# A change to a kernel

A Trainium2 kernel in raw Bass. Each change is traced through the code before it is run; then its result is given, and at the end why.

## The inputs

From the reference program:

~~~python
D_MODEL = 1024
BATCH = 1
SEQ = 256
DEPTH = 1
D_MIX = D_MODEL
D_LRU = D_MIX // 2
D_ATTN = D_MIX - D_LRU
N_LRU_BLOCKS = 8
LRU_BLOCK = D_LRU // N_LRU_BLOCKS
CONV_WIDTH = 4
LRU_C = 8.0
N_HEADS = 8
HEAD_DIM = D_ATTN // N_HEADS
MOBA_BLOCK = 256
MOBA_TOPK = 3
Q_CHUNK = 32
REL_BUCKETS = 32
REL_MAX_DIST = 128
N_GROUPS = 4
EXPERTS_PER_GROUP = 8
N_EXPERTS = N_GROUPS * EXPERTS_PER_GROUP
EXPERT_TOPK = 2
D_EXPERT = 256
MOE_ROWS = 128
LN_EPS = 1e-5
DEEPNORM_ALPHA = (2.0 * DEPTH) ** 0.25
DEEPNORM_BETA = (8.0 * DEPTH) ** -0.25
N_MOD = 6
D_IN_PROJ = 2 * D_LRU + 3 * D_ATTN
DEPTH_2 = 4
N_MIXERS = 3
N_SUB = 3
NORM_EPS = 1e-6
D_FF = 2816
MACARON_W = 0.5
N_A = (DEPTH_2 + 2) // 3
N_B = (DEPTH_2 + 1) // 3
N_C = DEPTH_2 // 3
N_A_VRES = max(N_A - 1, 0)
RW_HEAD = 64
RW_HEADS = D_MODEL // RW_HEAD
RW_DECAY_LORA = max(32, int(round(1.8 * D_MODEL ** 0.5 / 32)) * 32)
RW_AAA_LORA = max(32, int(round(1.8 * D_MODEL ** 0.5 / 32)) * 32)
RW_GN_EPS = 64e-5
MB_GROUPS = 8
def setup_inputs(seed=0):
    out = dict(first_inputs(seed))
    for name, value in second_inputs(seed + 1).items():
        if name != "x":
            out[name + "_2"] = value
    return out
def setup_inputs(seed=0):
    import zlib
    import numpy as np
    out = dict(_drawn_inputs(seed))
    spreads = {}
    factors = {'b_ada': 3.141,
     'conv_b': 7.651,
     'w_gate_a': 2.778,
     'b_gate_a': 8.0,
     'b_gate_x': 8.0,
     'norm_lru_g': 8.0,
     'norm_attn_g': 8.0,
     'b_router_group': 8.0,
     'b_router_expert': 26.595,
     'rw_w1_2': 8.0,
     'rw_w2_2': 8.0,
     'rw_a0_2': 6.151,
     'rw_k_k_2': 3.685,
     'rw_k_a_2': 3.339,
     'rw_ln_w_2': 5.434,
     'rw_ln_b_2': 8.0,
     'rw_v0_2': 64.0,
     'rw_v1_2': 21.52,
     'mb_conv_b_2': 7.457,
     'mb_D_2': 3.614,
     'mb_norm_g_2': 4.056,
     'sw_q_norm_2': 8.0,
     'sw_k_norm_2': 8.0,
     'sw_sinks_2': 64.0,
     'rw_v2_2': 8.0}
    for name, (base, spread) in spreads.items():
        noise = np.random.default_rng([zlib.crc32(name.encode()), seed]).standard_normal(out[name].shape)
        drawn = base * np.exp(spread * noise) if base else spread * noise
        out[name] = jnp.asarray(drawn.astype(out[name].dtype))
    for name, factor in factors.items():
        out[name] = (out[name] * factor).astype(out[name].dtype)
    return out
~~~

## The kernel

This version passes the check below. Parts that the changes do not touch are left out, as marked.

~~~python
from contextlib import ExitStack
import numpy as np
import concourse.bass as bass
from concourse import mybir
P = 128
SEQ = 256
D = 1024
KC = D // P
D_LRU, D_ATTN = 512, 512
HEADS_A, HEAD = 8, 64
REL_BUCKETS, REL_MAX_DIST = 32, 128
N_GROUPS, PER_GROUP = 4, 8
# ... lines 13 to 39 left out
def rows_padded(w):
    out = np.zeros((P, w.shape[1]), w.dtype)
# ... lines 42 to 104 left out
def weight_arrays(inp):
# ... lines 106 to 114 left out
    for key in ("gate_a", "gate_x"):
        w = np.zeros((P, D_LRU // P, P), np.float32)
# ... lines 117 to 169 left out
def column_array(inp):
    place, total = column_plan()
    out = np.zeros((P, total), np.float32)
# ... lines 173 to 203 left out
def const_plan():
    sizes = [("ident", P), ("ones", P), ("heads", P), ("below", HALF), ("above", LEVELS * HALF), ("strict", HALF), ("eye", HALF),
             ("causal", 2 * P), ("zeros", P), ("slide", 2 * RW_HEADS - 2),
# ... lines 207 to 212 left out
def const_array():
    place, total = const_plan()
    out = np.zeros((P, total), np.float32)
# ... lines 216 to 231 left out
    slide = np.zeros((P, 2 * RW_HEADS - 2))
# ... lines 233 to 235 left out
    band = np.zeros((P, 2, SEQ), np.float32)
# ... lines 237 to 246 left out
    hot = np.zeros((REL_BUCKETS + 1, 2 * SEQ), np.float32)
# ... lines 248 to 254 left out
        self.before = 0
# ... lines 256 to 261 left out
class Core:
    def __init__(self, nc, stream, cols_dram, consts_dram, place, fill):
# ... lines 264 to 287 left out
        self.zeros = nc.alloc_sbuf_tensor("zeros_split", [P, 4 * P], mybir.dt.float32r)
# ... lines 289 to 292 left out
        self.psum = nc.alloc_psum_tensor("banks", [P, 8, 512], F32)
# ... lines 294 to 301 left out
    def weight_slots(self, i):
        return [self.bufs_split[:, i, 0:D], self.bufs_split[:, i, D:2 * D], self.w_spare[:]]
    def const(self, name):
        at, n = const_plan()[0][name]
        return self.consts[:, at:at + n]
    def load_const(self, sync, name, dst):
        at, n = const_plan()[0][name]
        s = self.event("constant_loaded")
        sync.dma_start(dst, self.consts_dram[:, at:at + n]).then_inc(s.sem, s.count(16))
        sync.wait_ge(s.sem, s.made)
    def col(self, name):
        at, n = column_plan()[0][name]
        return self.cols[:, at:at + n]
    def event(self, name):
        if name not in self.names:
            self.names[name] = Event(self.nc, name)
        return self.names[name]
    def end_stage(self):
        for s in self.names.values():
            s.before = s.made
    def load_ahead(self, sync, upto_key, upto=0, after=None):
        if upto_key:
            upto = min(len(self.fill), self.place[upto_key][0] + SLOTS)
        for u in range(self.loaded_units, upto):
            if u >= SLOTS:
                sync.wait_ge(self.freed.sem, u - SLOTS + 1)
            n = self.fill[u]
            sync.dma_start(self.ring[:, u % SLOTS, 0:n], self.stream[u, :, 0:n])\
                .then_inc(self.loaded[u % SLOTS].sem, self.loaded[u % SLOTS].count(16))
            if after:
                after(u - SLOTS)
        self.loaded_units = max(self.loaded_units, upto)
    def weights(self, pe, key):
        unit, at, n, _ = self.place[key]
        pe.wait_ge(self.loaded[unit % SLOTS].sem, 16 * (unit // SLOTS + 1))
        return self.ring[:, unit % SLOTS, at:at + n]
    def used(self, pe, key, instruction, done=None):
        last_of_unit = self.place[key][3]
        if done:
            instruction.then_inc(done.sem, done.count(1))
            if last_of_unit:
                pe.wait_ge(done.sem, done.made)
                pe.nop().then_inc(self.freed.sem, self.freed.count(1))
        elif last_of_unit:
            instruction.then_inc(self.freed.sem, self.freed.count(1))
    def project(self, pe, key, rhs, out, done=None, kcs=KC, m=P, arrived=None):
        w = self.weights(pe, key).rearrange("p (k m) -> p k m", k=kcs)
        for k in range(kcs):
            if arrived:
                pe.wait_ge(arrived.sem, arrived.at(k + 1))
            last = pe.matmul(out, w[:, k, :], rhs(k), start=(k == 0), stop=(k == kcs - 1))
        self.used(pe, key, last, done)
def weight_high(core, act, b, key, slots, done):
    high = core.event("w_high")
    unit, at, n, _ = core.place[key]
    act.wait_ge(core.loaded[unit % SLOTS].sem, 16 * (unit // SLOTS + 1))
    if b >= len(slots):
        act.wait_ge(done.sem, done.at(b - len(slots) + 1))
    act.activation(slots[b % len(slots)], core.ring[:, unit % SLOTS, at:at + n], ACT.Copy).then_inc(high.sem, high.count(1))
def weight_low(core, dve, b, key, slots):
    high, low = core.event("w_high"), core.event("w_low")
    unit, at, n, _ = core.place[key]
    dve.wait_ge(high.sem, high.at(b + 1))
    dve.tensor_tensor(core.ring_split[unit % SLOTS][:, at:at + n], core.ring[:, unit % SLOTS, at:at + n],
                      slots[b % len(slots)].bitcast(F32), ALU.subtract).then_inc(low.sem, low.count(1))
def weight_parts(core, b, key, slots, kcs=KC):
    unit, at, n, _ = core.place[key]
    return [w.rearrange("p (k m) -> p k m", k=kcs) for w in (slots[b % len(slots)], core.ring_split[unit % SLOTS][:, at:at + n])]
def three_products(pe, out, w, x, start, stop):
    (w_high, w_low), (x_high, x_low) = w, x
    pe.matmul(out, w_high, x_high, start=start, stop=False, skip_group_check=True)
    pe.matmul(out, w_high, x_low, start=False, stop=False, skip_group_check=True)
    return pe.matmul(out, w_low, x_high, start=False, stop=stop, skip_group_check=True)
def project_split(core, pe, b, key, slots, x, out, done, kcs=KC):
    low = core.event("w_low")
    w = weight_parts(core, b, key, slots, kcs)
    pe.wait_ge(low.sem, low.at(b + 1))
    for k in range(kcs):
        last = three_products(pe, out, [part[:, k, :] for part in w], [part[:, k, :] for part in x], k == 0, k == kcs - 1)
    core.used(pe, key, last, done)
# ... lines 382 to 388 stand in the diff
            pe.wait_ge(arrived.sem, arrived.at(k // per + 1))
        for b in range(2):
            last = three_products(pe, bank[:, b * SEQ:(b + 1) * SEQ], [part[:, k, :] for part in w[b]], [part[:, k, :] for part in x],
                                  False, k == kcs - 1)
            if k == kcs - 1:
                core.used(pe, keys[b], last, done)
def split_low(core, dve, out, rows, high, shift, c, arrived, lowered):
    dve.wait_ge(arrived.sem, arrived.at(c + 1))
    dve.scalar_tensor_tensor(out[:, c, :], rows[:, c, :], shift[:, c:c + 1], high[:, c, :].bitcast(F32), ALU.add, ALU.subtract)\
        .then_inc(lowered.sem, lowered.count(1))
def chain(core, eng, name):
    s = core.event(f"{name}_step")
    def link(instruction):
        instruction.then_inc(s.sem, s.count(1))
        eng.wait_ge(s.sem, s.made)
        return instruction
    return link
def setup_stage(core, x_in):
    with core.nc.Block() as block:
        @block.sync
        def _(sync):
            s = core.event("setup_loaded")
            sync.dma_start(core.consts[:], core.consts_dram[:, 0:const_plan()[0]["band"][0]]).then_inc(s.sem, s.count(16))
            sync.dma_start(core.cols[:], core.cols_dram).then_inc(s.sem, s.count(16))
            sync.dma_start(core.x[:], x_in.rearrange("(c p) t -> p c t", p=P)).then_inc(s.sem, s.count(16))
            sync.wait_ge(s.sem, s.at(48))
    core.end_stage()
def store_stage(core, out):
    with core.nc.Block() as block:
        @block.sync
        def _(sync):
            s = core.event("stored")
            sync.dma_start(out.rearrange("(c p) t -> p c t", p=P), core.x[:]).then_inc(s.sem, s.count(16))
            sync.wait_ge(s.sem, s.at(16))
    core.end_stage()
def ada_quarter(core, dve, q, slot, c_row, into):
    done = core.event("ada_step")
    w = slot[:, q * D:(q + 1) * D]
    dve.tensor_tensor_reduce(w, w, c_row, 1.0, 0.0, ALU.mult, ALU.add, into).then_inc(done.sem, 1)
FIRST_HALVES, SECOND_HALVES = 4, 4
def first_ada_stage(core, cent, squares):
    slots = [core.bufs[:, 4 + 2 * q:6 + 2 * q, :].rearrange("p b n -> p (b n)") for q in range(3)]
    c_row = core.bufs[:, 3, D:2 * D]
    table = core.small[:, 0:HEADS_A]
    rows = [core.bufs[:, q, :] for q in range(2)]
    buckets = core.bufs[:, 2, 0:2 * SEQ]
    bank = lambda h: core.psum[:, 4 + h % 4, :]
    with core.nc.Block() as block:
        summed, mean_spread, centered, squared, square_sums, root_spread = (core.event(n) for n in (
            "x_summed", "x_spread", "centered", "squared", "square_sum", "spread"))
        c_loaded, silu_ready, step = core.event("c_loaded"), core.event("c_silu"), core.event("ada_step")
        loaded = [core.event(f"ada_loaded{q}") for q in range(3)]
        table_ready, buckets_loaded, distances, copied, stored = (
            core.event(n) for n in ("table", "buckets_loaded", "distances", "rows_copied", "rows_stored"))
        @block.sync
        def _(sync):
            sync.dma_start(c_row, core.c_rows[0:1, :].to_broadcast([P, D])).then_inc(c_loaded.sem, c_loaded.count(16))
            at, n = const_plan()[0]["buckets"]
            sync.dma_start(buckets, core.consts_dram[:, at:at + n]).then_inc(buckets_loaded.sem, buckets_loaded.count(16))
            sync.wait_ge(table_ready.sem, table_ready.at(1))
            sync.dma_start(table[0:REL_BUCKETS, :], core.rel_bias).then_inc(table_ready.sem, table_ready.count(16))
            for k in range(FIRST_HALVES):
                if k >= 3:
                    sync.wait_ge(step.sem, step.at(4 * (k - 2)))
                sync.dma_start(slots[k % 3], core.ada[k, :, :]).then_inc(loaded[k % 3].sem, loaded[k % 3].count(16))
            for q in range(2):
                sync.wait_ge(copied.sem, copied.at(4 * q + 4))
                sync.dma_start(core.scratch[:, 4 * q:4 * q + 4, :], rows[q].rearrange("p (h j) -> p h j", h=4))\
                    .then_inc(stored.sem, stored.count(16))
            core.load_ahead(sync, None, SLOTS - 1)
            sync.wait_ge(stored.sem, stored.at(32))
        @block.scalar
        def _(act):
            act.wait_ge(c_loaded.sem, c_loaded.at(16))
            act.activation(c_row, c_row, ACT.Silu).then_inc(silu_ready.sem, silu_ready.count(1))
            act.activation(core.zeros[:].rearrange("p (a t) -> p a t", t=P), core.const("zeros").unsqueeze(1).to_broadcast([P, 4, P]), ACT.Copy)
            center_on_scalar(core, act, cent, squares, centered, squared)
            root_of_tokens(core, act)
            for h in range(HEADS_A):
                act.wait_ge(distances.sem, distances.at(h + 1))
                act.activation(rows[h // 4][:, (h % 4) * 512:(h % 4 + 1) * 512], bank(h), ACT.Copy)\
                    .then_inc(copied.sem, copied.count(1))
        @block.tensor
        def _(pe):
            meaned, inverse = core.event("token_mean"), core.event("inverse")
            token_sums(core, pe, core.x, 0, None, summed)
            pe.wait_ge(meaned.sem, meaned.at(1))
            spread_tokens(core, pe, 0, MEAN_BANK, mean_spread)
            token_sums(core, pe, squares, 0, squared, square_sums, per=2)
            pe.wait_ge(inverse.sem, inverse.at(1))
            spread_tokens(core, pe, 2, ROOT_BANK, root_spread)
            pe.wait_ge(table_ready.sem, table_ready.at(17))
            pe.wait_ge(buckets_loaded.sem, buckets_loaded.at(16))
            for h in range(HEADS_A):
                if h >= 4:
                    pe.wait_ge(copied.sem, copied.at(h - 3))
                pe.matmul(bank(h), table[0:REL_BUCKETS + 1, h:h + 1].to_broadcast([REL_BUCKETS + 1, P]),
                          buckets[0:REL_BUCKETS + 1, :], start=True, stop=True).then_inc(distances.sem, distances.count(1))
        @block.vector
        def _(dve):
            dve.memset(table[0:REL_BUCKETS + 1, :], 1.0).then_inc(table_ready.sem, table_ready.count(1))
            dve.wait_ge(summed.sem, summed.at(1))
            mean_of_tokens(core, dve, 0)
            dve.wait_ge(mean_spread.sem, mean_spread.at(1))
            center_on_vector(core, dve, cent, core.x, centered)
            dve.wait_ge(square_sums.sem, square_sums.at(1))
            inverse_root_of_tokens(core, dve, 0, float(D), LN_EPS)
            dve.wait_ge(silu_ready.sem, silu_ready.at(1))
            for k in range(FIRST_HALVES):
                dve.wait_ge(loaded[k % 3].sem, loaded[k % 3].at(16 * (k // 3 + 1)))
                for q in range(4):
                    ada_quarter(core, dve, q, slots[k % 3], c_row, core.mod_sums[:, 4 * k + q:4 * k + q + 1])
            dve.wait_ge(step.sem, step.at(4 * FIRST_HALVES))
            n = 4 * FIRST_HALVES
            link = chain(core, dve, "dve")
            link(dve.tensor_tensor(core.mod[:, 0:n], core.mod_sums[:, 0:n], core.col("b_ada")[:, 0:n], ALU.add))
            dve.tensor_scalar(core.gain[:], core.mod[:, KC:2 * KC], 1.0, None, ALU.add)
# ... lines 506 to 514 stand in the diff
                             start=(c == first), stop=(c == first + n - 1))
    last.then_inc(summed.sem, summed.count(1))
def spread_tokens(core, pe, column, bank, spread, at=0):
    for t in range(2):
        last = pe.matmul(core.psum[:, bank, at + t * P:at + (t + 1) * P],
                         core.by_token[:, column + t:column + t + 1].to_broadcast([P, P]), core.const("ident"),
                         start=True, stop=True)
    last.then_inc(spread.sem, spread.count(1))
def root_of_tokens(core, act, turn=0, n=2):
    scaled, rooted = core.event("scaled"), core.event("rooted")
    act.wait_ge(scaled.sem, scaled.at(turn + 1))
    act.activation(core.by_token[:, 2:2 + n], core.by_token[:, 2:2 + n], ACT.Sqrt).then_inc(rooted.sem, rooted.count(1))
def inverse_root_of_tokens(core, dve, bank, count, eps, turn=0, n=2):
    scaled, rooted, inverse = core.event("scaled"), core.event("rooted"), core.event("inverse")
    dve.tensor_scalar(core.by_token[:, 2:2 + n], core.psum[:, bank:bank + n, 0], 1.0 / count, eps, ALU.mult, ALU.add)\
        .then_inc(scaled.sem, scaled.count(1))
    dve.wait_ge(rooted.sem, rooted.at(turn + 1))
    dve.reciprocal(core.by_token[:, 2:2 + n], core.by_token[:, 2:2 + n]).then_inc(inverse.sem, inverse.count(1))
def mean_of_tokens(core, dve, bank):
    meaned = core.event("token_mean")
    dve.tensor_scalar(core.by_token[:, 0:2], core.psum[:, bank:bank + 2, 0], -1.0 / D, None, ALU.mult)\
        .then_inc(meaned.sem, meaned.count(1))
class NextNorm:
    def __init__(self, core, kind, squares, bank, eps=NORM_EPS, turn=0):
        self.core, self.kind, self.squares, self.bank, self.eps, self.turn = core, kind, squares, bank, eps, turn
        self.ready, self.squared, self.summed, self.spread = (core.event(n) for n in ("x_ready", "x_squared", "x_summed", "x_spread"))
    def on_tensor(self, pe):
# ... lines 542 to 555 stand in the diff
    def on_scalar(self, act):
        if self.kind == "root":
            for c in range(KC):
                self.square(act, c)
            root_of_tokens(self.core, act, self.turn)
    def on_vector(self, dve):
        dve.wait_ge(self.summed.sem, self.summed.at(1))
        if self.kind == "mean":
            mean_of_tokens(self.core, dve, self.bank)
        else:
            inverse_root_of_tokens(self.core, dve, self.bank, float(D), self.eps, self.turn)
def apply_root(core, dve, out, rows, gain, c):
    applied = core.event("norm_applied")
    dve.scalar_tensor_tensor(out[:, c, :], rows[:, c, :], gain[:, c:c + 1], core.psum[:, ROOT_BANK, 0:SEQ], ALU.mult, ALU.mult)\
        .then_inc(applied.sem, applied.count(1))
def apply_shift(core, act, out, rows, shift, c, shifted):
    applied = core.event("norm_applied")
    act.wait_ge(applied.sem, applied.at(c + 1))
    act.activation(out[:, c, :], rows[:, c, :], ACT.Identity, bias=shift[:, c:c + 1]).then_inc(shifted.sem, shifted.count(1))
def center_on_vector(core, dve, cent, src, centered):
    mean = core.psum[:, MEAN_BANK, 0:SEQ].unsqueeze(1).to_broadcast([P, 2, SEQ])
    for c in range(0, KC, 2):
        dve.tensor_tensor(cent[:, c:c + 2, :], src[:, c:c + 2, :], mean, ALU.add).then_inc(centered.sem, centered.count(1))
def center_on_scalar(core, act, cent, squares, centered, squared):
    for c in range(0, KC, 2):
        act.wait_ge(centered.sem, centered.at(c // 2 + 1))
        act.activation(squares[:, c:c + 2, :], cent[:, c:c + 2, :], ACT.Square).then_inc(squared.sem, squared.count(1))
def center_stage(core, cent, squares, gain, shift, dst, pre=None, then=None):
    with core.nc.Block() as block:
        centered, squared, summed, spread, shifted = (
            core.event(n) for n in ("centered", "squared", "square_sum", "spread", "x_ready"))
        after = NextNorm(core, then, squares, 6, turn=1) if then else None
        @block.tensor
        def _(pe):
            inverse = core.event("inverse")
            token_sums(core, pe, squares, 4, squared, summed, per=2)
            pe.wait_ge(inverse.sem, inverse.at(1))
            spread_tokens(core, pe, 2, ROOT_BANK, spread)
            if after:
                after.on_tensor(pe)
        @block.scalar
        def _(act):
            center_on_scalar(core, act, cent, squares, centered, squared)
            root_of_tokens(core, act)
            for c in range(KC):
                apply_shift(core, act, dst, cent, shift, c, shifted)
                if c and then == "root":
                    after.square(act, c - 1)
            if then == "root":
                after.square(act, KC - 1)
                root_of_tokens(core, act, turn=1)
        @block.vector
        def _(dve):
            link = chain(core, dve, "dve")
            center_on_vector(core, dve, cent, core.x, centered)
            if pre:
                pre(dve, link)
            dve.wait_ge(summed.sem, summed.at(1))
            inverse_root_of_tokens(core, dve, 4, float(D), LN_EPS)
            dve.wait_ge(spread.sem, spread.at(1))
            for c in range(KC):
                apply_root(core, dve, cent, cent, gain, c)
            if after:
                after.on_vector(dve)
    core.end_stage()
def pair_norm_stage(core, rows, squares, gains):
    n = KC // 2
    with core.nc.Block() as block:
        squared, summed, spread = (core.event(x) for x in ("squared", "square_sum", "spread"))
        @block.tensor
        def _(pe):
            inverse = core.event("inverse")
            token_sums(core, pe, squares, 4, squared, summed, n=n)
            token_sums(core, pe, squares, 6, squared, summed, n=n, first=n)
            pe.wait_ge(inverse.sem, inverse.at(1))
            for q in range(2):
                spread_tokens(core, pe, 2 + 2 * q, ROOT_BANK, spread, at=q * SEQ)
        @block.scalar
        def _(act):
            for c in range(KC):
                act.activation(squares[:, c, :], rows[:, c, :], ACT.Square).then_inc(squared.sem, squared.count(1))
            root_of_tokens(core, act, n=4)
        @block.vector
        def _(dve):
            dve.wait_ge(summed.sem, summed.at(2))
# ... lines 641 to 646 left out
def glu_stage(core, key, n, src, residual, gates=None, ada=None, shift=None, early=0, pre=None, then=None, next_key=None):
# ... lines 648 to 655 left out
    after = NextNorm(core, then, core.buf(6), 0) if then else None
    next_early = 2 if next_key else 0
    with nc.Block() as block:
# ... lines 659 to 677 left out
        def in_turns(eng, unit, turn_end=None):
            for first, last, with_ada in ((0, ada_turns, True), (ada_turns, turns, False)):
                if first < last:
                    with eng.Fori(first, last) as turn:
# ... lines 682 to 699 left out
        def _(pe):
            def three(out, w, x, start, stop):
                pe.matmul(out, w(0), x(0), start=start, stop=False, skip_group_check=True)
                pe.matmul(out, w(0), x(1), start=False, stop=False, skip_group_check=True)
                return pe.matmul(out, w(1), x(0), start=False, stop=stop, skip_group_check=True)
# ... lines 705 to 714 left out
            def first_up_products():
                pe.matmul(core.psum[:, 0, :], core.zeros[:, 0:P], core.zeros[:], start=True, stop=True)
# ... lines 717 to 744 left out
            for b in range(4):
                pe.matmul(core.psum[:, 4 + b, :], core.zeros[:, 0:P], core.zeros[:], start=True, stop=True)
# ... lines 747 to 850 left out
        def _(dve):
            ready = act_done if gates is None else gated
# ... lines 853 to 856 left out
            def product(j, at):
                dve.wait_ge(ready.sem, ready.at(at))
# ... lines 859 to 938 left out
            for c in range(KC):
# ... lines 940 to 942 left out
                if after:
                    added.then_inc(after.ready.sem, after.ready.count(1))
# ... lines 945 to 965 left out
def first_projection_stage(core, rows, shift, raw, xc, y_act, qk, v_tok):
# ... lines 967 to 970 left out
    with core.nc.Block() as block:
        projected, raw_copied, u_high, u_low, convolved, summed = (
# ... lines 973 to 1089 left out
        bank = lambda g: core.psum[:, 2 * g:2 * g + 2, :].rearrange("p b (c t) -> p (b c) t", t=SEQ)
# ... lines 1091 to 1142 left out
def attention_stage(core, heads, q, k, v, bias, out, s_buf, p_buf, pt_buf, sinks=None):
# ... lines 1144 to 1146 left out
    bank = lambda n, h: core.psum[:, 2 * n + h % 2, :].rearrange("p (a t) -> p a t", a=2)
# ... lines 1148 to 1240 left out
def first_output_stage(core, merged, residual, pre, c_row):
    y = core.psum[:, 0:4, :].rearrange("p b (c t) -> p (b c) t", t=SEQ)
    after = NextNorm(core, "mean", None, 4)
    slots = [core.bufs[:, 4 + 2 * q:6 + 2 * q, :].rearrange("p b n -> p (b n)") for q in range(2)]
    first, count = FIRST_HALVES + SECOND_HALVES, 12 - FIRST_HALVES - SECOND_HALVES
    with core.nc.Block() as block:
# ... lines 1247 to 1249 left out
        def _(sync):
            for k in range(count):
                if k >= 2:
                    sync.wait_ge(step.sem, step.at(4 * (k - 1)))
                sync.dma_start(slots[k % 2], core.ada[first + k, :, :]).then_inc(ada_loaded[k % 2].sem, ada_loaded[k % 2].count(16))
# ... lines 1255 to 1261 left out
        def _(dve):
            link = chain(core, dve, "dve")
            pre(dve, link)
            for k in range(count):
                dve.wait_ge(ada_loaded[k % 2].sem, ada_loaded[k % 2].at(16 * (k // 2 + 1)))
                for q in range(4):
                    at = 4 * (first + k) + q
# ... lines 1269 to 1271 left out
            dve.tensor_tensor(core.mod[:, 4 * first:6 * KC], core.mod_sums[:, 4 * first:6 * KC], core.col("b_ada")[:, 4 * first:6 * KC], ALU.add)
            for c in range(KC):
                if c % 2 == 0:
                    dve.wait_ge(projected.sem, projected.at(c + 2))
                residual(dve, y, c).then_inc(after.ready.sem, after.ready.count(1))
            after.on_vector(dve)
    core.end_stage()
def output_stage(core, key, n, rows, high, low, slots, residual, pre, next_key=None):
    y = core.psum[:, 0:4, :].rearrange("p b (c t) -> p (b c) t", t=SEQ)
    after = NextNorm(core, "root", core.buf(9), 4)
# ... lines 1282 to 1285 left out
    with core.nc.Block() as block:
# ... lines 1287 to 1293 left out
        def _(pe):
            project_first_pair(core, pe, keys[0:2], slots, (high, low), core.psum[:, 0, :], u_low, projected, kcs=n, per=2)
# ... lines 1296 to 1312 left out
        def _(dve):
# ... lines 1314 to 1326 left out
            for c in range(KC):
                if c % 2 == 0:
                    dve.wait_ge(projected.sem, projected.at(c + 2))
                residual(dve, y, c).then_inc(after.ready.sem, after.ready.count(1))
# ... lines 1331 to 1442 left out
    rows = lambda x, h: x[HEAD * (h % 2):HEAD * (h % 2) + HEAD, h // 2, :]
# ... lines 1444 to 1462 left out
def head_rms_stage(core, x, n, gains, squares, roots):
    banks = core.psum[:, 0:8, :].rearrange("p b (c t) -> p (b c) t", t=SEQ)
    with core.nc.Block() as block:
        squared, summed, scaled, rooted = (core.event(s) for s in ("squared", "square_sum", "scaled", "rooted"))
        @block.scalar
        def _(act):
            for c in range(n):
                act.activation(squares[:, c, :], x[:, c, :], ACT.Square).then_inc(squared.sem, squared.count(1))
# ... lines 1471 to 1473 left out
        def _(pe):
            for c in range(n):
                pe.wait_ge(squared.sem, squared.at(c + 1))
                last = pe.matmul(banks[:, c, :], core.const("heads"), squares[:, c, :], start=True, stop=True)
            last.then_inc(summed.sem, summed.count(1))
        @block.vector
        def _(dve):
            link = chain(core, dve, "dve")
            dve.wait_ge(summed.sem, summed.at(1))
# ... lines 1483 to 1563 left out
    rows = lambda x, c, h: x[HEAD * (h % 2):HEAD * (h % 2) + HEAD, c, :]
# ... lines 1565 to 1574 left out
def rwkv_projection_stage(core, jobs, h, dx, xs, after=None):
# ... lines 1576 to 1788 left out
def value_mix_stage(core, v, gate, first, v_first):
    with core.nc.Block() as block:
        read = core.event("v_first_read")
        @block.sync
        def _(sync):
            sync.dma_start(first, v_first).then_inc(read.sem, read.count(16))
        @block.vector
        def _(dve):
            link = chain(core, dve, "dve")
            dve.wait_ge(read.sem, read.at(16))
            link(dve.tensor_tensor(first, first, v, ALU.subtract))
            link(dve.tensor_tensor(first, first, gate, ALU.mult))
            link(dve.tensor_tensor(v, v, first, ALU.add))
# ... lines 1802 to 1893 left out
def rwkv_chunk_stage(core, r, k, v, a, b, level_bufs, solve_buf, wide):
# ... lines 1895 to 1903 left out
    scaled = core.state[:, 1, :].rearrange("p (c m) -> p c m", m=HEAD)
    bank = lambda q: core.psum[:, q, :]
    zeros = core.zeros
# ... lines 1907 to 1915 left out
    with core.nc.Block() as block:
# ... lines 1917 to 1921 left out
        wait = lambda eng, name, count: eng.wait_ge(sig[name].sem, sig[name].at(count))
        done = lambda instruction, name: instruction.then_inc(sig[name].sem, sig[name].count(1))
        @block.tensor
        def _(pe):
# ... lines 1926 to 1957 left out
            def products_with_k(n, part):
# ... lines 1959 to 1964 left out
                first = (5, 2)[part]
                for h in range(4 * part, 4 * part + 4):
                    at = (h // 2 - 2 * part) * SEQ
                    last = pe.matmul(bank(first + h % 2)[:, at:at + SEQ], rows(k, n, h), a_and_r(n, h), start=True, stop=True)
# ... lines 1969 to 1975 left out
            def c_products(n):
# ... lines 1977 to 1982 left out
                if ck:
                    for parity in range(2):
                        pe.matmul(bank(4 + parity)[:, 0:4 * HEAD], zeros[:, 0:P], zeros[:, 0:4 * HEAD], start=True, stop=True)
                    for h in range(8):
                        pe.matmul(out(h), rows(a, n, h), scaled[HEAD * (h % 2):HEAD * (h % 2) + HEAD, 4 * g + h // 2, :],
                                  start=False, stop=False, skip_group_check=True)
                for h in range(8):
                    last = pe.matmul(out(h), ak_t[:, h, :], tok[:, 2, h // 2, (h % 2) * HEAD:(h % 2 + 1) * HEAD],
                                     start=not ck, stop=True, skip_group_check=True)
# ... lines 1992 to 2009 left out
            def y_products(n):
# ... lines 2011 to 2015 left out
                if ck:
                    pe.matmul(bank(2), zeros[:, 0:P], zeros[:], start=True, stop=True)
                    for h in range(8):
                        pe.matmul(out(h), scaled[half(h), 4 * g + h // 2, :], rows(r, n, h), start=False, stop=False,
                                  skip_group_check=True)
                for h in range(8):
                    pe.matmul(out(h), tok[:, 2, h // 2, half(h)], rk_t[:, h, :], start=not ck, stop=False, skip_group_check=True)
                    last = pe.matmul(out(h), u_[:, h, :], rb_t[:, h, :], start=False, stop=True, skip_group_check=True)
# ... lines 2024 to 2156 left out
        def _(dve):
# ... lines 2158 to 2176 left out
            def k_copies(n, part):
                wait(dve, "k_products", 2 * n + part + 1)
                first, heads = (5, 2)[part], slice(4 * part, 4 * part + 4)
                banks = core.psum[:, first:first + 2, :].rearrange("p b (c a t) -> p c b a t", c=2, a=2)
# ... lines 2181 to 2246 left out
def rwkv_norm_stage(core, n, y, cent, tmp, bonus, g, out):
    flat = lambda x: x.rearrange("p c t -> p (c t)")
    sums = lambda q: core.psum[:, 4 * q:4 * q + 4, :].rearrange("p b t -> p (b t)")
    with core.nc.Block() as block:
        mean, centered, squared, summed, scaled, rooted, inverse, spread = (
            core.event(x) for x in ("mean_sum", "centered", "squared", "square_sum", "scaled", "rooted", "inverse", "spread"))
        by_head, head_sums = core.rstd[0:RW_HEADS, :], core.psum[0:RW_HEADS, 4, 0:SEQ]
        @block.tensor
        def _(pe):
# ... lines 2256 to 2258 left out
            pe.wait_ge(squared.sem, squared.at(1))
            sum_heads(core, pe, head_sums, tmp).then_inc(summed.sem, summed.count(1))
# ... lines 2261 to 2263 left out
        def _(act):
            act.wait_ge(centered.sem, centered.at(1))
            act.activation(flat(tmp), flat(cent), ACT.Square).then_inc(squared.sem, squared.count(1))
# ... lines 2267 to 2269 left out
        def _(dve):
# ... lines 2271 to 2274 left out
            dve.wait_ge(summed.sem, summed.at(1))
# ... lines 2276 to 2415 left out
    rows = lambda q: work[0:H, q * SEQ:(q + 1) * SEQ]
# ... lines 2417 to 2478 left out
        rows = core.psum[:, 1:3, :].rearrange("p b (h a t) -> p (b h) a t", h=2, a=2)
# ... lines 2480 to 2572 left out
def group_rms_stage(core, y, squares, roots):
    sums = core.psum[:, 0:4, :].rearrange("p b (g t) -> p (b g) t", t=SEQ)
    with core.nc.Block() as block:
        squared, summed, scaled, rooted = (core.event(s) for s in ("squared", "square_sum", "scaled", "rooted"))
        @block.scalar
        def _(act):
            for g in range(MB_GROUPS):
                act.activation(squares[:, 2 * g:2 * g + 2, :], y[:, 2 * g:2 * g + 2, :], ACT.Square)\
                    .then_inc(squared.sem, squared.count(1))
# ... lines 2582 to 2584 left out
        def _(pe):
            for g in range(MB_GROUPS):
                pe.wait_ge(squared.sem, squared.at(g + 1))
                for c in range(2):
                    last = pe.matmul(sums[:, g, :], core.const("ones"), squares[:, 2 * g + c, :], start=(c == 0), stop=(c == 1))
            last.then_inc(summed.sem, summed.count(1))
        @block.vector
        def _(dve):
            link = chain(core, dve, "dve")
            dve.wait_ge(summed.sem, summed.at(1))
# ... lines 2595 to 2622 left out
def layer_ffn(core, i, s, early, next_key=None):
# ... lines 2624 to 2636 left out
    layer_ffn(core, i, 0, early=2 if i else 0)
    (rwkv, mamba, window_attention)[i % 3](core, i)
    layer_ffn(core, i, 1, early=0 if i % 3 == 1 else 3, next_key=f"ffn{i + 1}0" if i + 1 < DEPTH_2 else None)
def build(nc, place, fill, parts, stream, ada, c_rows, cols, consts, rel_bias, x_in, out):
    core = Core(nc, stream, cols, consts, place, fill)
    core.rel_bias, core.ada = rel_bias, ada
    core.c_rows = c_rows
    core.gates = nc.dram_tensor("gate_rows", (N_EXPERTS, SEQ), F32, kind="Internal").ap()
    core.scratch = nc.dram_tensor("bias_rows", (P, HEADS_A, 2 * SEQ), F32, kind="Internal").ap()
    core.v_first = nc.dram_tensor("v_first", (P, KC, SEQ), F32, kind="Internal").ap()
    setup_stage(core, x_in)
    if "first" in parts:
# ... lines 2649 to 2653 left out
PARTS = ("first", "L0", "L1", "L2", "L3")
def kernel(**inputs):
# ... lines 2656 to 2659 left out
    stream = np.zeros((len(fill), P, UNIT), np.float32)
    weights = weight_arrays(inp)
    for key, (unit, at, n, _) in place.items():
# ... lines 2663 to 2679 left out
~~~

## The check

Each version is built for the chip and then run in the instruction-level simulator with its race detector on. The run must end, and the outputs must be finite and agree with the reference within bounds. A version can fail by a data race, a semaphore race, a deadlock, NaN or inf, wrong values, a read of memory that it has not written, or a refusal by the build. The simulator fills memory that was never written with NaN and refuses most reads of bytes that still belong to an earlier tile. The race detector takes semaphore waits and drains, with what follows from them, as order. Queue order serves between TensorE's matmuls and transposes, except in the row-tile case below; on another engine it does not order a compute instruction's write after an earlier compute instruction's read, whatever the distance. It also counts as data races, when nothing orders them, two engines on one PSUM bank and 32-partition quadrant, reads included; two matmuls from different row tiles of one tiling mode into one bank and quadrant; and two Pool instructions in which different Q7 cores both read or both write the same 16 partitions, the cores being counted from each operand's start partition. A wait on an engine's compute instruction covers its earlier compute instructions. Most reads of SBUF or PSUM bytes last written under another tensor's name are refused, padding included.

## Change 1, to the kernel above

~~~diff
--- before.py
+++ after.py
@@ -382,7 +382,8 @@
 def project_first_pair(core, pe, keys, slots, x, bank, arrived, done, kcs=KC, per=1):
     low = core.event("w_low")
     w = [weight_parts(core, b, key, slots, kcs) for b, key in enumerate(keys)]
-    pe.matmul(bank, core.zeros[:, 0:P], core.zeros[:], start=True, stop=True)
+    for _ in range(10):
+        pe.matmul(bank, core.zeros[:, 0:P], core.zeros[:], start=True, stop=True)
     pe.wait_ge(low.sem, low.at(2))
     for k in range(kcs):
         if k % per == 0:
@@ -506,9 +507,13 @@
             step.made += 4 * FIRST_HALVES
     core.end_stage()
 MEAN_BANK, ROOT_BANK = 2, 3
-def token_sums(core, pe, rows, bank, arrived, summed, n=KC, per=1, first=0):
+def zero_products(core, pe, bank, n):
+    for _ in range(n):
+        pe.matmul(core.psum[:, bank, SEQ:2 * SEQ], core.zeros[:, 0:P], core.zeros[:, 0:SEQ], start=False, stop=True, skip_group_check=True)
+def token_sums(core, pe, rows, bank, arrived, summed, n=KC, per=1, first=0, filled=0):
     for c in range(first, first + n):
         if arrived and c % per == 0:
+            zero_products(core, pe, bank, filled)
             pe.wait_ge(arrived.sem, arrived.at(c // per + 1))
         for t in range(2):
             last = pe.matmul(core.psum[:, bank + t, 0:1], rows[:, c, t * P:(t + 1) * P], core.const("ones")[:, 0:1],
@@ -542,14 +547,16 @@
         core = self.core
         if self.kind == "mean":
             meaned = core.event("token_mean")
-            token_sums(core, pe, core.x, self.bank, self.ready, self.summed)
+            token_sums(core, pe, core.x, self.bank, self.ready, self.summed, filled=1)
             pe.wait_ge(meaned.sem, meaned.at(1))
             spread_tokens(core, pe, 0, MEAN_BANK, self.spread)
         else:
             inverse = core.event("inverse")
-            token_sums(core, pe, self.squares, self.bank, self.squared, self.summed)
+            token_sums(core, pe, self.squares, self.bank, self.squared, self.summed, filled=1)
+            zero_products(core, pe, self.bank, 6)
             pe.wait_ge(inverse.sem, inverse.at(self.turn + 1))
             spread_tokens(core, pe, 2, ROOT_BANK, self.spread)
+            zero_products(core, pe, self.bank, 4)
     def square(self, act, c):
         act.wait_ge(self.ready.sem, self.ready.at(c + 1))
         act.activation(self.squares[:, c, :], self.core.x[:, c, :], ACT.Square).then_inc(self.squared.sem, self.squared.count(1))
~~~

### Trace

**Step 1, the hunks.**
- Hunk 1, `project_first_pair`: the single zero matmul into `bank` (512 columns, `start=True`) becomes ten. It reads `core.zeros`; no semaphore is touched.
- Hunk 2: new `zero_products(core, pe, bank, n)`, with n matmuls to `core.psum[:, bank, 256:512]`, `start=False`, reading `core.zeros[:, 0:P]` and `core.zeros[:, 0:256]`. `token_sums` gains `filled=0` and, when `arrived` is set and `c % per == 0`, calls it before the wait.
- Hunk 3, `NextNorm.on_tensor`: both branches pass `filled=1`. The root branch adds 6 zero products before the `inverse` wait and 4 after `spread_tokens`. All go to `self.bank`, with no increment.

**Step 2, are the ten matmuls of hunk 1 legal and harmless?** Each one is the old instruction, with a [128,128] stationary operand, 512 moving columns and one bank. `zeros` is allocated `[P, 4 * P]`, float32r, so 512 columns exist. It is written by the `core.zeros[:]...` activation in `first_ada_stage`, under its own name, when that stage runs. Trip 1 clears the bits, writes 0 and sets the bits; trips 2 to 10 repeat this. TensorE matmuls start and complete in program order, so the later `three_products(..., False, ...)` adds onto 0 with the bits set. In `output_stage` the bank is `core.psum[:, 0, :]`, and readers of y wait on `projected`, which only later matmuls raise. The repeats precede any `projected` increment, so they give no reader a new overlap. Hunk 1 leaves the values as they were.

**Step 3, operands of `zero_products`.** Output width is 256 fp32, columns 256 to 511, bytes 1024 to 2047 of one 2 KiB bank. Stationary and moving operands are both SBUF float32r, the same pair already used with `zeros[:, 0:4 * HEAD]` in the chunk stage, where 4 * 64 = 256. The output is PSUM written by TensorE. No space grows. Nothing suggests a build refusal.

**Step 4, can the zero products spoil a sum?** The sums live in `psum[:, bank + t, 0:1]`. Run the root branch with bank 4, per=1. At c=0 the zero product goes to bank 4 columns 256:512 without `start`, then comes the wait. Then t=0 with `start=True` clears bank 4's bits and writes column 0; t=1 does the same in bank 5. At c=1 the zero product finds bits clear in columns 256:512, so it overwrites with 0 and sets only those columns. The bit of column 0 stays set. The t=0 matmul then adds. At c=7 the zero product adds 0 to 0, and the last t=1 matmul carries `summed`. Since none of the zero products uses `start=True`, no partial sum loses its bit. By the page "PSUM — Partial Sum Buffer" of the Trainium skill, among matmuls like these bits are cleared only by a first-in-group one and set by column, so the result is unchanged.

At c=0 a set bit from an earlier kernel or stage would add 0 to old contents in columns 256:512. Those columns are not read by the norm, which takes `core.psum[:, bank:bank + n, 0]`. No wrong value follows from this in the printed lines.

**Step 5, does the zero product before the first wait meet another engine?** In `first_output_stage` and `output_stage`, y fills banks 0 to 3 and `NextNorm` has bank 4. The residual reads of y do not touch bank 4. In `center_stage` the norm's bank is 6 and the preceding sums sit in banks 4 and 5, with spreads in 3. In `glu_stage` the bank is 0, which also holds the up products (`core.psum[:, 0, :]`); whether the readers of those are all covered by earlier PE waits stands in left-out lines. That place stays open.

**Step 6, the mean branch after the sums.** The last matmul increments `summed`. PE next executes `pe.wait_ge(meaned.sem, meaned.at(1))`, with no zero product between. DVE waits for `summed`, reads banks `bank` and `bank + 1` column 0 in `mean_of_tokens`, and increments `meaned` on that read. PE then writes MEAN_BANK 2. With bank 4, no PE write meets the DVE read of bank 4. This branch closes with the `meaned` wait.

**Step 7, the root branch after the sums.** What lies between the `summed` increment and the `inverse` wait? PE's order is now:
- last sum matmul, `last.then_inc(summed.sem, ...)`
- `zero_products(core, pe, self.bank, 6)`
- `pe.wait_ge(inverse.sem, ...)`

DVE's order is:
- `dve.wait_ge(self.summed.sem, self.summed.at(1))`
- `dve.tensor_scalar(core.by_token[:, 2:2 + n], core.psum[:, bank:bank + n, 0], ...)`, n=2
- wait for `rooted`, then `reciprocal`, which increments `inverse`.

Take `output_stage`, bank 4. `summed` is raised by the c=7, t=1 matmul. DVE may now read bank 4 and bank 5, all 128 partitions. PE holds six matmuls to bank 4, all 128 partitions, and nothing makes them wait. `inverse` comes after DVE's read but is waited for only after the sixth. `summed` covers PE's earlier matmuls, not the later ones. No path orders the six writes before or after the read.

**Step 8, do disjoint columns rescue it?** The read takes column 0 and the writes take columns 256:512, so no byte is shared. The conflict is by bank and quadrant: the same PSUM page says a TensorE write and a VectorE read on one bank and 32-partition quadrant collide even at disjoint columns. The stated check counts that as a data race. All four quadrants of bank 4 are involved. The suspicion becomes a fault.

**Step 9, how often and where?** `output_stage` builds `NextNorm(core, "root", core.buf(9), 4)`. `center_stage` with `then == "root"` has the same form with bank 6, and `glu_stage` with a root norm has it with bank 0. `inverse_root_of_tokens` is called by `on_vector` with the very same `self.bank`, so the overlap does not depend on a particular stage's choice.

**Step 10, the four trailing products.** They follow `pe.wait_ge(inverse.sem, ...)`. `inverse` comes from the `reciprocal` after `rooted`, and `rooted` follows `scaled`, raised by the PSUM read itself. That read has completed, so the four writes to `self.bank` do not meet it. Other engines' later uses of ROOT_BANK 3 do not meet banks 0, 4 or 6.

**Step 11, semaphores and progress.** No increment is added or removed. `at(...)` targets stay the same, and every wait still has its producer. Neither a hang nor a semaphore race arises.

**Step 12, weighing.** Values should remain right and the build should accept the code. The fault is the six zero products between `summed` and `inverse`, unordered against the VectorE read of the same bank on every schedule. The possible early-zero overlap in bank 0 of `glu_stage` would be the same class. The forecast is a data race, as a PSUM bank conflict.

Verdict before the run: it fails with a data race (chance of passing: 4 in 100).

### Result

The version failed with a data race.

~~~text
PsumBankConflict: PSUM bank conflict (core 0): DVE READ(banks) and the earlier PE WRITE(banks) both use PSUM bank 6, partitions 0-31, and nothing orders them: the earlier instruction is PE instruction #5485 and engine DVE is only synchronized with PE instructions through #5479.
Prior Instruction I-5239 :  PE Matmult out=[dt.float32@banks_set+3328:[[4096, 128], [1, 256]]] in=[dt.float32r@zeros_split_set:[[512, 128], [1, 256]], dt.float32r@zeros_split_set:[[512, 128], [1, 128]]] start_tensor_calc=False stop_tensor_calc=True tile_size=(128, 128) tile_position=(0, 0) 
Current Instruction I-5317 : DVE TensorScalarPtr wait:S[x_summed]>=5 out=[dt.float32@by_token_set+2:[[8, 128], [1, 2]]] in=[dt.float32@banks_set+3072:[[4096, 128], [512, 2]], 0.0009765625, 0.000001] op0=AluOpType.mult reverse0=False op1=AluOpType.add reverse1=False apply_transpose=False is_tensor_scalar_addr=False is_scalar_tensor_tensor=False is_tensor_tensor_scan=False negate_second_output=False  update:S[scaled]++1
  Fil
~~~

## Trying a fix

Step 7 found it; bank 6 places it in `center_stage`, where `after` is `NextNorm(..., 6, turn=1)`. 3328 = 6·512 + 256 is a zero product's output; 3072 = 6·512 starts the DVE read waiting for `x_summed` ≥ 5. PE #5485 lies past the covered #5479.

~~~diff
--- before.py
+++ after.py
@@ -554,5 +554,5 @@
             inverse = core.event("inverse")
             token_sums(core, pe, self.squares, self.bank, self.squared, self.summed, filled=1)
-            zero_products(core, pe, self.bank, 6)
+            zero_products(core, pe, ROOT_BANK, 6)
             pe.wait_ge(inverse.sem, inverse.at(self.turn + 1))
             spread_tokens(core, pe, 2, ROOT_BANK, self.spread)
~~~

The VectorE read takes only banks 6 and 7, 4 and 5, or 0 and 1, so bank 3 is clear of it. Earlier `apply_root` or y reads of bank 3 precede the eighth `squared`, which PE awaits first. `spread_tokens` later overwrites columns 0:256 with `start=True`. All six products stay. The remaining risk is bank 0 or 3 in `glu_stage`, where unprinted readers are likely covered by earlier waits. Chance of passing: 86 in 100.

The patched version passed the check.

The run confirms that moving the six products to `ROOT_BANK` removes the conflict; the patched version was not run on a chip. This cures the fault: no wait is added, all six products still precede the `inverse` wait, and no part of the change is given up. The forecast's "likely covered" for `glu_stage` rested on left-out lines, and the check found no conflict there.

## Why change 1 failed

A TensorE write and a VectorE read of one bank and quadrant need an order even at disjoint columns, by the check's text and the Trainium skill's "PSUM — Partial Sum Buffer". Before the change, PE went from the sum that raises `summed` straight to the `inverse` wait, so nothing of its own met the read; the change put six zero products to the bank being read between the two.

On a chip. A chip could be harmed too (not run): where the two accesses overlap in time, that page reports `PSUM_COLLISION`, status 1004 and mostly wrong data for colliding reads.

The trace in hindsight. The forecast of a data race was right. Steps 7 and 8 decided it and hold, and step 9 named `center_stage` with bank 6, although step 7 worked the case with bank 4. Step 5 left the early zero product on bank 0 in `glu_stage` open because its lines are left out. The patched version keeps that product on bank 0 and passed, so the check found no unordered access there.

To carry over. When filler matmuls are added after the matmul that signals a reader and before a PE wait that is ordered after that reader's access, check that they share no PSUM bank and 32-partition quadrant with what the reader takes, and that other engines' accesses to the place chosen instead are ordered; other columns of the same bank and quadrant do not help.
